# A change to a kernel

A Trainium2 kernel in raw Bass. Each change is traced through the code before it is run; then its result is given, and at the end why.

## The inputs

From the reference program:

~~~python
D_MODEL = 1024
BATCH = 1
SEQ = 256
DEPTH = 1
HEAD_DIM = 64
Q_BLOCK = 128
EPS = 1e-6
NEG = -1e30
FORCE_SCORE = 1e4
SB_HEADS = 8
SB_W = SB_HEADS * HEAD_DIM
NSA_HEADS = 8
NSA_GROUPS = 2
NSA_HPG = NSA_HEADS // NSA_GROUPS
NSA_W = NSA_HEADS * HEAD_DIM
NSA_KV_W = NSA_GROUPS * HEAD_DIM
CMP_LEN = 32
CMP_STRIDE = 16
SEL_BLOCK = 64
SEL_TOPN = 4
WINDOW = 256
HGRN_HEADS = 4
HGRN_DK = 128
HGRN_DV = 128
HGRN_K_W = HGRN_HEADS * HGRN_DK
HGRN_V_W = HGRN_HEADS * HGRN_DV
HGRN_CHUNK = 64
N_BRANCH = 3
IN_SPLITS = (SB_W, SB_W, SB_W, NSA_W, 6 * NSA_KV_W, 3 * NSA_HEADS, HGRN_K_W, HGRN_K_W, HGRN_V_W, HGRN_V_W, N_BRANCH * D_MODEL)
IN_WIDTH = sum(IN_SPLITS)
PEER_HEADS = 8
PEER_NKEYS = 128
PEER_EXPERTS = PEER_NKEYS * PEER_NKEYS
PEER_TOPK = 16
PEER_QDIM = 128
PEER_TOK_CHUNK = 128
DEPTH_2 = 2
N_A_LAYERS = DEPTH_2 // 2
N_B_LAYERS = DEPTH_2 - N_A_LAYERS
D_FF = 256 * ((8 * D_MODEL // 3 + 255) // 256)
CONV_WIDTH = 3
N_HEADS = D_MODEL // (2 * HEAD_DIM)
def setup_inputs(seed=0):
    out = dict(first_inputs(seed))
    for name, value in second_inputs(seed + 1).items():
        if name != "x":
            out[name + "_2"] = value
    return out
def setup_inputs(seed=0):
    import zlib
    import numpy as np
    out = dict(_drawn_inputs(seed))
    spreads = {}
    factors = {'norm_mix': 3.025,
     'norm_ffn': 15.169,
     'hgrn_norm': 6.316,
     'g_kv_2': 3.285,
     'g_subln_2': 50.901,
     'nsa_cmp_pe': 5.588}
    for name, (base, spread) in spreads.items():
        noise = np.random.default_rng([zlib.crc32(name.encode()), seed]).standard_normal(out[name].shape)
        drawn = base * np.exp(spread * noise) if base else spread * noise
        out[name] = jnp.asarray(drawn.astype(out[name].dtype))
    for name, factor in factors.items():
        out[name] = (out[name] * factor).astype(out[name].dtype)
    return out
~~~

## The kernel

This version passes the check below. Parts that the changes do not touch are left out, as marked.

~~~python
from contextlib import ExitStack
import concourse.bass as bass
import concourse.mybir as mybir
import numpy as np
F32, F32R = mybir.dt.float32, mybir.dt.float32r
U32 = mybir.dt.uint32
ALU = mybir.AluOpType
ACT = mybir.ActivationFunctionType
AX = mybir.AxisListType
P = 128
T, D = 256, 1024
TT = T // P
# ... lines 13 to 17 left out
SB_W = NSA_W = HG_W = 512
PAIRS = SB_W // P
# ... lines 20 to 22 left out
HG_HEADS = 4
LEVELS = 8
# ... lines 25 to 30 left out
PE_HEADS, PE_K, PE_KEYS = 8, 16, 128
RING, GROUP = 8, 4
DIAGS = 8
LAMBDA_INIT = 0.8 - 0.6 * float(np.exp(-0.3))
DIFF_HEADS = 8
# ... lines 36 to 40 left out
    def add(name, count, pieces=1, words=PANEL, banks=(0, 1)):
# ... lines 42 to 60 left out
        add(name, 1, banks=())
# ... lines 62 to 72 left out
NP = len(PLAN)
FIRST = {}
for _p, _e in enumerate(PLAN):
    FIRST.setdefault(_e[0], _p)
BANK = [e[3] for e in PLAN]
WORDS = [e[2] for e in PLAN]
LANDED = [16 * sum(PLAN[q][1] for q in range(p % SLOTS, p + 1, SLOTS)) for p in range(NP)]
EVAC = [sum(b is not None for b in BANK[:p]) for p in range(NP + 1)]
# ... lines 81 to 101 left out
def build(nc, io):
    ctx = ExitStack()
    with ctx:
        def sb(name, shape, dt=F32):
            return ctx.enter_context(nc.sbuf_tensor(name, shape, dt))
        def sem(name):
            return ctx.enter_context(nc.semaphore(name))
# ... lines 109 to 120 left out
        cols = sb("cols", [P, 256])
# ... lines 122 to 192 left out
        pe_sc = carve(2, PE_HEADS, PE_KEYS)
# ... lines 194 to 205 left out
        pe_q = arena[:, 0:PE_HEADS * T].rearrange("p (h t) -> p h t", h=PE_HEADS)
# ... lines 207 to 222 left out
        PS = ctx.enter_context(nc.psum_tensor("ps", [P, 4, 512], F32))
        ACC = ctx.enter_context(nc.psum_tensor("acc", [P, 4, 512], F32))
# ... lines 225 to 233 left out
        evacuated = sem("evacuated")
# ... lines 235 to 249 left out
        o_hi, o_lo = sem("o_hi"), sem("o_lo")
        n_blk, n_kc, n_kc_ready = sem("n_blk"), sem("n_kc"), sem("n_kc_ready")
# ... lines 252 to 258 stand in the diff
        m_zero, m_added, m_mul = sem("m_zero"), sem("m_added"), sem("m_mul")
        m_hi, m_lo = sem("m_hi"), sem("m_lo")
        pe_scored, pe_sc_ready = sem("pe_scored"), sem("pe_sc_ready")
# ... lines 262 to 272 left out
        def wait(eng, s, value):
            if not isinstance(value, int) or value > 0:
                eng.wait_ge(s, value)
# ... lines 276 to 375 left out
        def _(pool):
# ... lines 377 to 420 left out
            for l in range(1, LEVELS - 1):
# ... lines 422 to 427 left out
            pool.wait_ge(evacuated, EVAC[FIRST["nsa_q"]])
# ... lines 429 to 434 left out
            peeled(pool, PAIRS, stage)
            pool.wait_ge(sb_out, 2 * PAIRS)
            g.memset(vc, 0.0).then_inc(n_kc_ready, 1)
# ... lines 438 to 444 stand in the diff
            pool.wait_ge(o_lo, 2 * PAIRS)
            g.memset(q_lev, 0.0).then_inc(h_zero, 1)
            g.memset(k_lev, 0.0).then_inc(h_zero, 1)
# ... lines 448 to 452 left out
            spread = {"hg": io["hgrn_norm"], "peer": io["norm_ffn"], "final": io["norm_final"].unsqueeze(0),
# ... lines 454 to 456 left out
            gain_free = {"peer": (h_silu, 5), "final": (gain_used, TT), "p0": (x_updated, X_AT["final"]),
# ... lines 458 to 462 left out
            def load_gain(name):
                pool.wait_ge(*gain_free[name])
                src = spread[name]
# ... lines 466 to 472 stand in the diff
                wait(pool, used[w], PE_K * n + GROUP * (r + 1) - RING)
                own = slice(r * GROUP, (r + 1) * GROUP)
                g.tensor_copy(idx_now[:, w, own], pe_idx[:, bass.ds(n * PE_K + r * GROUP, GROUP)]).then_inc(idx_copied, 1)
# ... lines 476 to 498 left out
                norm_tile("final", t)
                norm_tile("f0", t)
# ... lines 501 to 512 stand in the diff
            post("p1")
            norm("kv")
            post("p2")
            norm("attn")
            load_gain("diff")
            pool.wait_ge(evacuated, EVAC[FIRST["o"]])
# ... lines 519 to 525 left out
            with pool.Fori(1, DIFF_HEADS // 2) as i:
                stage_diff(i)
            norm("diff")
            post("pa")
            norm("f3")
            post("p3")
        @block.scalar
        def _(act):
            def split(p, m=0, i=0):
# ... lines 535 to 537 left out
                nc.scalar.activation(hi[s][:, 0:WORDS[p]], raw[s][:, 0:WORDS[p]], ACT.Copy).then_inc(hi_done, 1)
            def evac(p, out, func=ACT.Copy, scale=1.0, in_=None, m=0, i=0):
                act.wait_ge(panel_used, p + m * i + 1)
                nc.scalar.activation(out, bank(BANK[p]) if in_ is None else in_, func, scale=scale).then_inc(evacuated, 1)
# ... lines 542 to 552 left out
            def norm_rows(name):
# ... lines 554 to 557 left out
                nc.scalar.activation(xn[:, 1, :], x[:, 1, :], ACT.Copy, scale=rstd[:, k, 1:2]).then_inc(rows_ready[1], 1)
            def turn(name, out, gain):
                for b in range((SEND[name] - SBASE[name]) // 2):
# ... lines 561 to 563 left out
                    if gain is None:
                        nc.scalar.activation(out[:, 2 * b:2 * b + 2, :], src, ACT.Copy).then_inc(turned_hi, 2)
# ... lines 566 to 573 left out
            nc.scalar.activation(cols[:, :], bank(3)[:, 0:256], ACT.Copy).then_inc(cols_ready, 1)
# ... lines 575 to 587 left out
            def sb_pair(i):
# ... lines 589 to 594 left out
                for a in range(2):
                    act.wait_ge(sb_turned, 2 * i + a + 1)
                    wait(act, sb_out, 2 * i + a - 1)
                    nc.scalar.activation(sb_pt[a].rearrange("p a b -> p (a b)"), bank(6 + a)[:, 0:3 * P], ACT.Copy).then_inc(sb_pt_ready, 1)
                act.wait_ge(sb_out, 2 * i + 2)
                nc.scalar.activation(oh[:, 0, bass.ds(i, 1), :], bank(3)[:, 0:T].rearrange("p (a t) -> p a t", a=1), ACT.Copy).then_inc(o_hi, 1)
            peeled(act, PAIRS, sb_pair)
            act.wait_ge(o_lo, PAIRS)
# ... lines 603 to 609 left out
            for j, (k_, v_) in enumerate(((n_ksel, n_vsel), (n_kwin, n_vwin))):
# ... lines 611 to 614 left out
                nc.scalar.activation(v_, b[:, T:2 * T].rearrange("p (t n) -> p t n", t=TT), ACT.Copy).then_inc(evacuated, 1)
# ... lines 616 to 620 left out
            nc.scalar.activation(kc[:, 0:N_CMP], bank(2)[:, 0:N_CMP], ACT.Copy)
            nc.scalar.activation(vc[0:N_CMP, 0, :], bank(3)[0:N_CMP, 0:HD], ACT.Copy)
            nc.scalar.activation(vc[0:N_CMP, 1, :], bank(4)[0:N_CMP, 0:HD], ACT.Copy).then_inc(n_kc_ready, 1)
            def nsa_exp(h, a):
                for br in range(2):
                    u = 2 * br + a
                    act.wait_ge(n_max, 2 * h + br + 1)
                    for t in range(TT):
                        nc.scalar.activation(n_sc[u][:, t, :], n_sc[u][:, t, :], ACT.Exp, bias=n_mx[:, u, t:t + 1],
                                             accum_out=n_sum[:, u, t:t + 1]).then_inc(n_exp, 1)
                act.wait_ge(c_shift, h + 1)
                nc.scalar.activation(n_scc[:, a], n_scc[:, a], ACT.Exp).then_inc(c_exp, 1)
            def nsa_turned(h, a):
                wait(act, n_out, h - 1)
                for br in range(2):
                    act.wait_ge(n_turned, 3 * h + br + 1)
                    nc.scalar.activation(n_pt[2 * br + a].rearrange("p a b -> p (a b)"), bank(br)[:, 0:3 * P], ACT.Copy).then_inc(n_pt_ready, 1)
                act.wait_ge(n_turned, 3 * h + 3)
                nc.scalar.activation(n_ptc[0:CPAD, a].rearrange("p t s -> p (t s)"), bank(3)[0:CPAD, 0:TT * P], ACT.Copy).then_inc(n_pt_ready, 1)
            def nsa_out(i):
# ... lines 641 to 654 stand in the diff
            h0 = FIRST["hg"]
            flat = lambda v, j: v[:, 2 * j:2 * j + 2, :].rearrange("p a t -> p (a t)")
            for j in range(2):
# ... lines 658 to 662 left out
                nc.scalar.activation(hg_t.rearrange("p a t -> p (a t)"), bank(BANK[h0 + j]), ACT.Copy).then_inc(evacuated, 1)
# ... lines 664 to 670 left out
            for j in range(2):
# ... lines 672 to 676 left out
                nc.scalar.activation(hg_t, b, ACT.Copy).then_inc(evacuated, 1)
            def hg_head(i):
                act.wait_ge(h_scored, i + 1)
                wait(act, h_out, i)
                nc.scalar.activation(a_x, bank(3)[:, 0:P], ACT.Copy).then_inc(h_cross, 1)
                act.wait_ge(h_out, i + 1)
                nc.scalar.activation(hg_o[:, :, bass.ds(i * P, P)], bank(2)[:, 0:2 * P].rearrange("p (t v) -> p t v", t=TT), ACT.Copy).then_inc(h_o_ready, 1)
# ... lines 684 to 695 left out
            for half in range(2):
                act.wait_ge(m_added, 5 + half)
                nc.scalar.activation(xh[:, 4 * half:4 * half + 4, :], m_t[:, 4 * half:4 * half + 4, :], ACT.Copy).then_inc(m_hi, 1)
            for j in range(4):
                split(FIRST["w_out"] + j + 2)
            act.wait_ge(evacuated, EVAC[FIRST["peer_q"]])
            norm_rows("peer")
            turn("peer", xh, "peer")
            p0 = FIRST["peer_q"]
            for j in range(4):
# ... lines 706 to 715 stand in the diff
                                     accum_out=pe_sum[:, bass.ds(n, 1)]).then_inc(exp_done, 1)
            def weights(n):
                act.wait_ge(u_used, PE_K * (n + 1))
# ... lines 719 to 721 left out
                for k in range(PE_K):
                    wait(act, v_used, PE_K * n + k + 1 - DIAGS)
                    nc.scalar.activation(diag[:, k % DIAGS, :], ident[:, :], ACT.Copy, scale=pe_act[:, k:k + 1]).then_inc(diag_ready, 1)
# ... lines 725 to 731 left out
            def ffn(f):
                p0 = FIRST[f"ffn{f}"]
                last = p0 + 3 * FF_STEPS - 1
                def silu(p, m=0, r=0):
                    act.wait_ge(panel_used, p + m * r + 1)
                    act.wait_ge(evacuated, along(EVAC, p, m, r))
                    nc.scalar.activation(ff_s.rearrange("p f t -> p (f t)"), bank(BANK[p]), ACT.Silu).then_inc(evacuated, 1)
                def upper(p, down_done, m=0, r=0):
                    act.wait_ge(evacuated, along(EVAC, p, m, r) + 2)
                    act.wait_ge(panel_used, down_done)
                    nc.scalar.activation(ah[:, :, :], ff_a, ACT.Copy).then_inc(ff_hi, 1)
# ... lines 743 to 758 left out
            def post(name, panels):
                k, after = NIDX[name], dict(POSTS)[name]
                for t in range(TT):
                    act.wait_ge(*((branch_half, [n for n, _ in POSTS].index(name) + 1) if t == 0 else (panel_used, panels)))
                    act.wait_ge(sumsq[1 - t], k + t)
                    nc.scalar.activation(sq_dump, ACC[:, 2 * t:2 * t + 2, :].rearrange("p b n -> p (b n)"), ACT.Square,
                                         accum_out=ss[:, k, t:t + 1]).then_inc(sumsq[t], 1)
                if after is None:
                    return
                k = NIDX[after]
                act.wait_ge(x_updated, X_AT[name] - 1)
                act.wait_ge(sumsq[1], k)
                nc.scalar.activation(sq_dump, x[:, 0, :], ACT.Square, accum_out=ss[:, k, 0:1]).then_inc(sumsq[0], 1)
                act.wait_ge(rstd_ready[0], k + 1)
                nc.scalar.activation(xn[:, 0, :], x[:, 0, :], ACT.Copy, scale=rstd[:, k, 0:1]).then_inc(rows_ready[0], 1)
                turn(after, xh, after)
# ... lines 775 to 779 left out
            def conv(j):
# ... lines 781 to 786 left out
                nc.scalar.activation(yh[:, bass.ds(2 * j, 2), :], cv_z, ACT.Copy).then_inc(cv_hi, 1)
# ... lines 788 to 804 left out
            post("p2", FIRST["q"])
# ... lines 806 to 811 left out
            def diff_exp(h, b):
                for c in range(2):
                    u = 2 * b + c
                    act.wait_ge(df_max, 2 * h + c + 1)
                    for t in range(TT):
                        nc.scalar.activation(df_sc[u][:, t, :], df_sc[u][:, t, :], ACT.Exp, bias=df_mx[:, u, t:t + 1],
                                             accum_out=df_sum[:, u, t:t + 1]).then_inc(df_exp, 1)
            def diff_turned(h, b):
                act.wait_ge(df_turned, h + 1)
                wait(act, df_out, h - 1)
                nc.scalar.activation(df_pt[b].rearrange("p n t -> p (n t)"), bank(b)[:, 0:3 * P], ACT.Copy).then_inc(df_pt_ready, 1)
            def diff_out(h, b):
                act.wait_ge(df_out, h + 1)
# ... lines 825 to 841 stand in the diff
            post("pa", FIRST["ffn3"])
            ffn(3)
            post("p3", NP)
        @block.vector
        def _(dve):
# ... lines 847 to 897 left out
            dve.wait_ge(evacuated, EVAC[FIRST["nsa_kv"] + 1])
            for w in range(2):
                src = n_cmp[:, w, :].rearrange("p (n l) -> p l n", l=CMP_STRIDE)
                for j in range(2):
                    l0 = j * CMP_STRIDE
                    pe_ = cols[:, 96 + l0:96 + l0 + CMP_STRIDE].unsqueeze(2).to_broadcast([P, CMP_STRIDE, N_CMP])
# ... lines 904 to 907 left out
            dve.wait_ge(evacuated, EVAC[FIRST["hg"]])
            SCORE_LINKS, SCALE_LINKS = 6, 8
# ... lines 910 to 916 left out
            def nsa_scores(h, i, a, before):
                then = nsa_links(before)
                wait(dve, n_turned, 3 * h - 3)
# ... lines 920 to 932 stand in the diff
                v.tensor_tensor(n_scc[:, a], n_scc[:, a], c_mx[:, a, :].unsqueeze(2).to_broadcast([P, TT, CPAD]), ALU.subtract).then_inc(c_shift, 1)
            def nsa_scale(h, i, a, before):
                then = nsa_links(before)
                gate = lambda br: n_gate[:, :, bass.ds(3 * (i + 4 * a) + br, 1)].rearrange("p t o -> p (t o)")
                dve.wait_ge(c_exp, h + 1)
                then(v.tensor_reduce(c_sum[:, a, :], n_scc[:, a], AX.X, ALU.add))
                then(v.reciprocal(c_sum[:, a, :], c_sum[:, a, :]))
                then(v.tensor_tensor(c_sum[:, a, :], c_sum[:, a, :], gate(0), ALU.mult))
                then(v.tensor_tensor(n_scc[:, a], n_scc[:, a], valid_c, ALU.mult))
                v.tensor_tensor(n_scc[:, a], n_scc[:, a], c_sum[:, a, :].unsqueeze(2).to_broadcast([P, TT, CPAD]), ALU.mult).then_inc(c_scaled, 1)
                for br in range(2):
                    u = 2 * br + a
                    dve.wait_ge(n_exp, 4 * h + 2 * br + 2)
                    then(v.reciprocal(n_coef[:, u, :], n_sum[:, u, :]))
                    then(v.tensor_tensor(n_coef[:, u, :], n_coef[:, u, :], gate(1 + br), ALU.mult))
                    for t in range(TT):
                        v.tensor_scalar(n_sc[u][:, t, :], n_sc[u][:, t, :], n_coef[:, u, t:t + 1], None, ALU.mult).then_inc(n_scaled, 1)
            def nsa_out(i):
                dve.wait_ge(o_hi, PAIRS + i + 1)
# ... lines 952 to 968 stand in the diff
            flat = lambda w, j: w[:, 2 * j:2 * j + 2, :].rearrange("p a t -> p (a t)")
            for j in range(2):
                split(h0 + j + 2)
                dve.wait_ge(evacuated, EVAC[h0 + j + 1])
# ... lines 973 to 975 left out
            dve.wait_ge(evacuated, EVAC[h0 + 4])
            v.tensor_scalar(hg_k, hg_f, -1.0, 1.0, ALU.mult, ALU.add).then_inc(h_silu, 1)
            dve.wait_ge(spread_loaded, 16)
            for j in range(2):
                split(h0 + j + 8)
                dve.wait_ge(evacuated, EVAC[h0 + 7 + j])
# ... lines 982 to 986 left out
            def hg_head(i):
# ... lines 988 to 997 left out
                v.tensor_copy(q_lev[:, 0, :], q).then_inc(h_lev, 1)
                v.tensor_copy(k_lev[:, 0, :], k).then_inc(h_lev, 1)
                for l in range(1, LEVELS + 1):
# ... lines 1001 to 1006 left out
                    v.tensor_tensor(qo, half(q, 1), half(f, 1), ALU.mult).then_inc(h_lev, 1)
                    v.tensor_tensor(ko, half(k, 0), half(s, 0), ALU.mult).then_inc(h_lev, 1)
# ... lines 1009 to 1013 left out
                    dve.wait_ge(h_lev, 18 * i + 2 * l + 2)
# ... lines 1015 to 1018 left out
                for t in range(TT):
                    dve.wait_ge(h_scored, i + 1)
                    wait(dve, h_out, i)
                    v.tensor_tensor(a_m[t], ACC[:, 2 * t:2 * t + 2, :].rearrange("p b (l t) -> p (b l) t", t=P), level_mask, ALU.mult).then_inc(h_masked, 1)
            peeled(dve, HG_HEADS, hg_head)
            k = NIDX["hg"]
            heads = lambda w: w.rearrange("p t (h d) -> p (t h) d", d=P)
# ... lines 1026 to 1029 left out
            for t in range(TT):
                own = slice(t * HG_HEADS, (t + 1) * HG_HEADS)
                v.tensor_reduce(ss[:, k, own], sq[:, own, :], AX.X, ALU.add).then_inc(sumsq[t], 1)
            for t in range(TT):
                own = slice(t * HG_HEADS, (t + 1) * HG_HEADS)
# ... lines 1035 to 1039 left out
            def merge(b):
                for half in range(2):
# ... lines 1042 to 1048 left out
                    v.tensor_tensor(m_tmp[half].rearrange("p (b f) t -> p b (f t)", b=2), gm[half].rearrange("p (b f) t -> p b (f t)", b=2),
                                    ACC[:, 2 * half:2 * half + 2, :], ALU.mult).then_inc(m_mul, 1)
# ... lines 1051 to 1057 left out
            for j in range(4):
# ... lines 1059 to 1062 left out
                v.tensor_tensor(xc, xc, bank(BANK[p]).rearrange("p (t n) -> p t n", t=TT), ALU.add).then_inc(evacuated, 1)
            dve.wait_ge(evacuated, EVAC[FIRST["peer_q"]])
            norm_rows("peer")
            turn("peer", xh, xl, "peer")
            dve.wait_ge(turned, XEND["peer"])
            dve.wait_ge(spread_loaded, 16 * 2)
            for t in range(TT):
                dve.wait_ge(rows_ready[t], XIDX["peer"] + 1)
# ... lines 1071 to 1142 left out
                wait(dve, diag_ready, PE_K * n)
                dve.wait_ge(gelu_done, n + 1)
                v.tensor_tensor(pe_act, pe_gate, pe_gelu, ALU.mult).then_inc(act_ready, 1)
# ... lines 1146 to 1158 stand in the diff
            weights(n)
            with dve.Fori(PE_HEADS, UNITS - 1) as n:
                best(n + 1, 1, n + 1 - PE_HEADS)
# ... lines 1162 to 1166 left out
            for t in range(TT):
                dve.wait_ge(v_used, PE_K * PE_HEADS * (t + 1))
                v.tensor_tensor(x[:, t, :], x[:, t, :], ACC[:, 2 * t:2 * t + 2, :].rearrange("p b n -> p (b n)"), ALU.add).then_inc(x_updated, 1)
# ... lines 1170 to 1182 left out
            def ffn(f):
                p0 = FIRST[f"ffn{f}"]
                last = p0 + 3 * FF_STEPS - 1
                def product(p, i, m=0, r=0):
                    dve.wait_ge(evacuated, along(EVAC, p, m, r))
                    dve.wait_ge(panel_used, p + m * r + 1)
                    wait(dve, ff_lo, FF_STEPS * f + i)
                    v.tensor_tensor(ff_a.rearrange("p f t -> p (f t)"), ff_s.rearrange("p f t -> p (f t)"), bank(BANK[p]), ALU.mult)\
                        .then_inc(evacuated, 1)
# ... lines 1192 to 1210 left out
            def post(name):
# ... lines 1212 to 1215 left out
                for t in range(TT):
                    dve.wait_ge(sumsq[t], k + 1)
                    v.tensor_tensor(xn[:, t, :], ACC[:, 2 * t:2 * t + 2, :].rearrange("p b n -> p (b n)"), gb[:, :], ALU.mult).then_inc(gain_used, 1)
# ... lines 1219 to 1234 left out
            def conv(j):
# ... lines 1236 to 1243 left out
                dve.wait_ge(evacuated, along(EVAC, p0 + 2, 3, j))
                dve.wait_ge(panel_used, p0 + 3 * j + 3)
                v.tensor_tensor(cv_u[:, :, CONV_W - 1:], cv_c, bank(BANK[p0 + 2]).rearrange("p (f t) -> p f t", f=2), ALU.mult).then_inc(evacuated, 1)
                dve.wait_ge(evacuated, along(EVAC, p0 + 3, 3, j))
# ... lines 1248 to 1279 left out
            DIFF_SCORE_LINKS, DIFF_MIX_LINKS = 4, 3
# ... lines 1281 to 1287 left out
            def diff_scores(h, b, before):
                then = diff_links(before)
                wait(dve, df_turned, h - 1)
                for c in range(2):
                    u = 2 * b + c
                    dve.wait_ge(df_scored, 2 * h + c + 1)
                    then(v.tensor_tensor(df_sc[u].rearrange("p t s -> p (t s)"), bank(4 + u), causal.rearrange("p t s -> p (t s)"), ALU.add))
                    then(v.tensor_reduce(df_mx[:, u, :], df_sc[u], AX.X, ALU.max))
                    v.tensor_scalar(df_mx[:, u, :], df_mx[:, u, :], -1.0, None, ALU.mult).then_inc(df_max, 1)
            def diff_mix(h, b, before):
                then = diff_links(before)
                p, q = 2 * b, 2 * b + 1
                dve.wait_ge(df_exp, 4 * h + 4)
                then(v.reciprocal(df_r[:, p:q + 1, :], df_sum[:, p:q + 1, :]))
                then(v.tensor_scalar(df_r[:, q, :], df_r[:, q, :], lam, None, ALU.mult))
                v.tensor_scalar(df_sc[p][:, 0, :], df_sc[p][:, 0, :], df_r[:, p, 0:1], None, ALU.mult)
                then(v.tensor_scalar(df_sc[p][:, 1, :], df_sc[p][:, 1, :], df_r[:, p, 1:2], None, ALU.mult))
                for t in range(TT):
# ... lines 1306 to 1321 stand in the diff
            dve.wait_ge(df_o_ready, DIFF_HEADS)
            link(v.tensor_tensor(xn[:, :, :], df_o, df_o, ALU.mult))
            for t in range(TT):
                own = slice(t * DIFF_HEADS, (t + 1) * DIFF_HEADS)
                v.tensor_reduce(ss[:, k, own], heads(xn[:, :, :])[:, own], AX.X, ALU.add).then_inc(sumsq[t], 1)
            dve.wait_ge(spread_loaded, 16 * (SPREAD.index("diff") + 1))
            for t in range(TT):
                own = slice(t * DIFF_HEADS, (t + 1) * DIFF_HEADS)
                o = heads(df_o)[:, own]
                dve.wait_ge(rstd_ready[t], k + 1)
                link(v.tensor_tensor(o, o, rstd[:, k, own].unsqueeze(2).to_broadcast([P, DIFF_HEADS, P]), ALU.mult))
                v.tensor_tensor(o, o, gb[:, 0:P].unsqueeze(1).to_broadcast([P, DIFF_HEADS, P]), ALU.mult).then_inc(rows_ready[t], 1)
# ... lines 1334 to 1336 left out
            post("pa")
            ffn(3)
            post("p3")
        @block.tensor
        def _(pe):
            def mm(out, l, r, first, last):
                return nc.tensor.matmul(out, l, r, start=first, stop=last)
            def begin(p, m=0, i=0):
                pe.wait_ge(lo_done, p + m * i + 1)
                if BANK[p] is not None:
                    wait(pe, evacuated, along(EVAC, p, m, i) - 1)
# ... lines 1348 to 1354 left out
            def feature_tile(p, f, out, kt=KD, rh=xh, rl=xl, stream=None):
                wh, wl = views(p, kt)
                c = slice(f * P, (f + 1) * P)
                for k in range(kt):
                    if stream:
                        pe.wait_ge(turned_lo, SBASE[stream] + k + 1)
# ... lines 1361 to 1368 left out
            def panel_a(p, m=0, i=0, stream=None):
                begin(p, m, i)
                for f in range(2):
                    last = feature_tile(p, f, bank(BANK[p])[:, f * T:(f + 1) * T], stream=None if f else stream)
                last.then_inc(panel_used, 1)
# ... lines 1374 to 1400 left out
            def sb_pair(i):
# ... lines 1402 to 1418 left out
                for a in range(2):
# ... lines 1420 to 1423 left out
                    mm(bank(3)[r, P:T], v_st[:, 1, r], sb_pt[a][:, 2, :], False, True).then_inc(sb_out, 1)
# ... lines 1425 to 1429 left out
            for j in range(2):
# ... lines 1431 to 1434 left out
                for t in range(TT):
                    last = token_tile(p, t, b[:, T + t * P:T + (t + 1) * P], slice(P, 2 * P))
# ... lines 1437 to 1440 left out
            pe.wait_ge(o_lo, PAIRS)
            for g in range(2):
                r = slice(g * HD, (g + 1) * HD)
                for l in range(CMP_LEN):
                    mm(bank(2)[r, 0:N_CMP], wcmp_k[r, l, :], cmp_blk[r, 0, l, :], l == 0, l == CMP_LEN - 1)
                for l in range(CMP_LEN):
                    last = mm(bank(3 + g)[0:N_CMP, 0:HD], cmp_blk[r, 1, l, :], wcmp_v[r, l, :], l == 0, l == CMP_LEN - 1)
            last.then_inc(n_kc, 1)
            pe.wait_ge(n_kc_ready, 3)
            pe.wait_ge(evacuated, EVAC[FIRST["hg"]])
            def nsa_scores(h, i, a):
                pe.wait_ge(n_staged, i + 1)
                r = slice(a * HD, (a + 1) * HD)
                for br, key in enumerate((n_ksel, n_kwin)):
                    wait(pe, n_max, 2 * h - 3 + br)
# ... lines 1456 to 1469 stand in the diff
                    pe.wait_ge(n_scaled, 4 * h + 2 * br + 2)
                    for n, (t, s) in enumerate(((0, 0), (1, 0), (1, 1))):
                        last = nc.tensor.transpose(bank(br)[:, n * P:(n + 1) * P], n_sc[2 * br + a][:, t, s * P:(s + 1) * P], ident[:, :])
                    last.then_inc(n_turned, 1)
                pe.wait_ge(c_scaled, h + 1)
                for t in range(TT):
                    last = nc.tensor.transpose(bank(3)[0:CPAD, t * P:(t + 1) * P], n_scc[:, a, t, :], ident[:, :])
                last.then_inc(n_turned, 1)
            def nsa_sum(h, i, a):
                pe.wait_ge(n_pt_ready, 3 * h + 3)
                if a == 0:
                    wait(pe, o_lo, PAIRS + i)
                r = slice(a * HD, (a + 1) * HD)
                for t in range(TT):
                    out = bank(2)[r, t * P:(t + 1) * P]
                    mm(out, vc[0:CPAD, a, :], n_ptc[0:CPAD, a, t, :], True, False)
                    for br, val in enumerate((n_vsel, n_vwin)):
                        pt = n_pt[2 * br + a]
                        for s in range(t + 1):
                            last = mm(out, val[:, s, r], pt[:, t + s, :], False, br == 1 and s == t)
# ... lines 1490 to 1528 stand in the diff
                    pe.wait_ge(h_masked, 2 * i + t + 1)
                    out = bank(2)[:, t * P:(t + 1) * P]
                    for l in range(LEVELS):
                        last = mm(out, a_m[t][:, l, :], hg_i[:, t, bass.ds(i * P, P)], l == 0, l == LEVELS - 1 and t == 0)
                pe.wait_ge(h_cross, i + 1)
                mm(out, a_x, hg_i[:, 0, bass.ds(i * P, P)], False, True).then_inc(h_out, 1)
# ... lines 1535 to 1537 left out
            def merge(b):
                for half in range(2):
                    p = FIRST["merge"] + 3 * half
                    for j in range(2):
                        panel_a(p + j, 6, b)
# ... lines 1543 to 1546 left out
                    for f in range(4):
                        last = feature_tile(p + 2, f, ACC[:, 2 * half + f // 2, (f % 2) * T:(f % 2 + 1) * T], PAIRS, rh, rl)
                    last.then_inc(panel_used, 1)
            peeled(pe, 3, merge)
            pe.wait_ge(m_lo, 2)
# ... lines 1552 to 1567 stand in the diff
                        slot = k % RING
                        pe.wait_ge(diag_ready, PE_K * n + k + 1)
                        pe.wait_ge(v_landed[slot], 16 * (PE_K // RING * n + k // RING + 1))
                        for half in range(2):
                            last = mm(ACC[:, 2 * t + half, :], diag[:, k % DIAGS, :], v_ring[slot][:, half * 512:(half + 1) * 512],
                                      first and k == 0, final and k == PE_K - 1)
                        last.then_inc(v_used, 1)
                n0 = t * PE_HEADS
                expert_sums(n0, first=True)
                with pe.Fori(n0 + 1, n0 + PE_HEADS - 1) as n:
                    expert_sums(n)
                expert_sums(n0 + PE_HEADS - 1, final=True)
# ... lines 1580 to 1639 left out
            def diff_scores(h, b):
                pe.wait_ge(df_staged, 2 * h + 2)
                for c in range(2):
                    u, r = 2 * b + c, slice(c * HD, (c + 1) * HD)
                    wait(pe, df_max, 2 * h - 3 + c)
                    for t in range(TT):
                        last = mm(bank(4 + u)[:, t * T:(t + 1) * T], df_qs[r, b, t * P:(t + 1) * P], df_ks[r, b, :], True, True)
                    last.then_inc(df_scored, 1)
            def diff_turn(h, b):
                pe.wait_ge(df_mixed, 2 * h + 2)
                wait(pe, df_pt_ready, h - 1)
                for n, (t, s) in enumerate(((0, 0), (1, 0), (1, 1))):
                    last = nc.tensor.transpose(bank(b)[:, n * P:(n + 1) * P], df_sc[2 * b][:, t, s * P:(s + 1) * P], ident[:, :])
                last.then_inc(df_turned, 1)
            def diff_values(h, b):
                pe.wait_ge(df_pt_ready, h + 1)
                wait(pe, df_o_ready, h - 1)
                out = bank(2 + b)
                val = lambda s: df_v[:, s, bass.ds(h * P, P)]
                mm(out[:, 0:P], df_pt[b][:, 0, :], val(0), True, True)
                mm(out[:, P:2 * P], df_pt[b][:, 1, :], val(0), True, False)
# ... lines 1661 to 1678 stand in the diff
            turn_after("pa")
            ffn(3)
def kernel(**inputs):
# ... lines 1682 to 1693 left out
~~~

## The check

Each version is built for the chip and then run in the instruction-level simulator with its race detector on. The run must end, and the outputs must be finite and agree with the reference within bounds. A version can fail by a data race, a semaphore race, a deadlock, NaN or inf, wrong values, a read of memory that it has not written, or a refusal by the build. The simulator fills memory that was never written with NaN and refuses most reads of bytes that still belong to an earlier tile.

## Change 1, to the kernel above

~~~diff
--- before.py
+++ after.py
@@ -252,7 +252,7 @@
         n_staged, n_scored, n_biased, n_max = sem("n_staged"), sem("n_scored"), sem("n_biased"), sem("n_max")
         n_exp, n_scaled, n_turned, n_pt_ready, n_out = sem("n_exp"), sem("n_scaled"), sem("n_turned"), sem("n_pt_ready"), sem("n_out")
         n_chain = sem("n_chain")
-        c_shift, c_exp, c_scaled = sem("c_shift"), sem("c_exp"), sem("c_scaled")
+        c_scored, c_shift, c_exp, c_scaled = sem("c_scored"), sem("c_shift"), sem("c_exp"), sem("c_scaled")
         h_silu, h_ones, h_lev, h_chain = sem("h_silu"), sem("h_ones"), sem("h_lev"), sem("h_chain")
         h_scored, h_masked, h_cross, h_out, h_o_ready = sem("h_scored"), sem("h_masked"), sem("h_cross"), sem("h_out"), sem("h_o_ready")
         h_zero = sem("h_zero")
@@ -438,7 +438,7 @@
             g.memset(kc, 0.0).then_inc(n_kc_ready, 1)
             pool.wait_ge(evacuated, EVAC[FIRST["hg"]])
             def stage_nsa(i):
-                wait(pool, n_scored, 6 * i)
+                wait(pool, c_scored, 2 * i)
                 g.tensor_copy(nq_st, n_q[:, bass.ds(i, 1), :].rearrange("p a t -> p (a t)")).then_inc(n_staged, 1)
             peeled(pool, PAIRS, stage_nsa)
             pool.wait_ge(n_out, 2 * PAIRS)
@@ -466,7 +466,7 @@
                 g.dma_start(gb[:, 0:src.shape[1]], src.partition_broadcast(P).rearrange("p a n -> p (a n)")).then_inc(spread_loaded, 16)
             load_gain("peer")
             norm("peer")
-            pool.wait_ge(pe_scored, TT)
+            pool.wait_ge(pe_scored, PE_HEADS // 2 + 1)
             tables_, rings, landed, used = ([io[w].rearrange("a e d -> (a e) d") for w in ("peer_u", "peer_v")], (u_ring, v_ring),
                                             (u_landed, v_landed), (u_used, v_used))
             def gather(w, n, r, count):
@@ -501,12 +501,12 @@
             def post(name):
                 load_gain(name)
                 norm(name)
-            post("p0")
             g.memset(cv_u, 0.0).then_inc(cv_pad, 1)
             table(g.memset(causal, 0.0))
             select(causal, [[P, TT], [-1, T]], 0, 1, ALU.is_ge, NEG)
             for k, nm in enumerate(("lambda_q1_2", "lambda_k1_2", "lambda_q2_2", "lambda_k2_2")):
                 g.dma_start(lam_in[:, k, :], io[nm].partition_broadcast(P).rearrange("p a n -> p (a n)")).then_inc(lam_loaded, 16)
+            post("p0")
             norm("conv")
             post("pc")
             norm("f1")
@@ -641,14 +641,15 @@
                 act.wait_ge(n_out, 2 * i + 2)
                 nc.scalar.activation(oh[:, 1, bass.ds(i, 1), :], bank(2)[:, 0:T].rearrange("p (a t) -> p a t", a=1), ACT.Copy).then_inc(o_hi, 1)
             def nsa_pair(i, more):
-                nsa_exp(2 * i + 1, 1)
-                nsa_turned(2 * i, 0)
                 if not isinstance(i, int) or i > 0:
                     nsa_out(i - 1)
+                for a in range(2):
+                    nsa_turned(2 * i + a, a)
                 if more:
-                    nsa_exp(2 * i + 2, 0)
-                nsa_turned(2 * i + 1, 1)
-            nsa_exp(0, 0)
+                    for a in range(2):
+                        nsa_exp(2 * i + 2 + a, a)
+            for a in range(2):
+                nsa_exp(a, a)
             skewed(act, PAIRS, nsa_pair)
             nsa_out(PAIRS - 1)
             act.wait_ge(o_lo, 2 * PAIRS)
@@ -706,10 +707,11 @@
                 if j < 3:
                     split(p0 + j + 2)
                 evac(p0 + j, pe_q[:, 2 * j:2 * j + 2, :].rearrange("p h t -> p (h t)"))
-            act.wait_ge(pe_scored, 1)
-            for a in range(2):
-                nc.scalar.activation(pe_sc[:, a].rearrange("p h k -> p (h k)"),
-                                     ACC[:, 2 * a:2 * a + 2, :].rearrange("p b n -> p (b n)"), ACT.Copy).then_inc(pe_sc_ready, 1)
+                act.wait_ge(pe_scored, j + 1)
+                own = slice(j % 2 * 2 * P, (j % 2 + 1) * 2 * P)
+                for a in range(2):
+                    nc.scalar.activation(pe_sc[:, a, 2 * j:2 * j + 2, :].rearrange("p h k -> p (h k)"), ACC[:, 2 * a + j // 2, own],
+                                         ACT.Copy).then_inc(pe_sc_ready, 1)
             def best_exp(n):
                 act.wait_ge(best_ready, n + 1)
                 nc.scalar.activation(pe_exp[:, bass.ds(n * PE_K, PE_K)], pe_best, ACT.Exp, bias=pe_nb,
@@ -825,17 +827,16 @@
                 nc.scalar.activation(df_o[:, :, bass.ds(h * P, P)], bank(2 + b)[:, 0:TT * P].rearrange("p (t e) -> p t e", t=TT),
                                      ACT.Copy).then_inc(df_o_ready, 1)
             def diff_pair(i, more):
-                diff_exp(2 * i + 1, 1)
-                diff_turned(2 * i, 0)
-                if not isinstance(i, int) or i > 0:
-                    diff_out(2 * i - 1, 1)
+                for b in range(2):
+                    diff_turned(2 * i + b, b)
                 if more:
-                    diff_exp(2 * i + 2, 0)
-                diff_turned(2 * i + 1, 1)
-                diff_out(2 * i, 0)
-            diff_exp(0, 0)
+                    for b in range(2):
+                        diff_exp(2 * i + 2 + b, b)
+                for b in range(2):
+                    diff_out(2 * i + b, b)
+            for b in range(2):
+                diff_exp(b, b)
             skewed(act, DIFF_HEADS // 2, diff_pair)
-            diff_out(DIFF_HEADS - 1, 1)
             turn("diff", xh, None)
             for j in range(4):
                 split(FIRST["o"] + j + 2)
@@ -920,13 +921,12 @@
                 slope = slopes[:, bass.ds(i + 4 * a, 1)]
                 for br in range(2):
                     u = 2 * br + a
-                    dve.wait_ge(n_scored, 3 * h + br + 1)
+                    dve.wait_ge(n_scored, 2 * h + br + 1)
                     then(v.scalar_tensor_tensor(out=n_sc[u].rearrange("p t s -> p (t s)"), in0=dist.rearrange("p t s -> p (t s)"),
                                                 scalar=slope, in1=bank(4 + 2 * a + br), op0=ALU.mult, op1=ALU.add))
                     then(v.tensor_reduce(n_mx[:, u, :], n_sc[u], AX.X, ALU.max))
                     v.tensor_scalar(n_mx[:, u, :], n_mx[:, u, :], -1.0, None, ALU.mult).then_inc(n_max, 1)
-                dve.wait_ge(n_scored, 3 * h + 3)
-                wait(dve, n_pt_ready, 3 * h - 3)
+                dve.wait_ge(c_scored, h + 1)
                 then(v.scalar_tensor_tensor(out=n_scc[:, a].rearrange("p t c -> p (t c)"), in0=dist_c.rearrange("p t c -> p (t c)"), scalar=slope,
                                             in1=bank(3)[:, T:T + TT * CPAD], op0=ALU.mult, op1=ALU.add))
                 then(v.tensor_reduce(c_mx[:, a, :], n_scc[:, a], AX.X, ALU.max))
@@ -952,17 +952,17 @@
                 v.tensor_tensor(ol[:, 1, bass.ds(i, 1), :], bank(2)[:, 0:T].rearrange("p (a t) -> p a t", a=1),
                                 oh[:, 1, bass.ds(i, 1), :].bitcast(F32), ALU.subtract).then_inc(o_lo, 1)
             def nsa_pair(i, more):
-                c = SCORE_LINKS + 2 * (SCORE_LINKS + SCALE_LINKS) * i
-                nsa_scores(2 * i + 1, i, 1, c)
-                nsa_scale(2 * i, i, 0, c + SCORE_LINKS)
+                c = 2 * SCORE_LINKS + 2 * (SCORE_LINKS + SCALE_LINKS) * i
+                for a in range(2):
+                    nsa_scale(2 * i + a, i, a, c + a * SCALE_LINKS)
                 if not isinstance(i, int) or i > 0:
                     nsa_out(i - 1)
-                c = c + SCORE_LINKS + SCALE_LINKS
+                c = c + 2 * SCALE_LINKS
                 if more:
-                    nsa_scores(2 * i + 2, i + 1, 0, c)
-                    c = c + SCORE_LINKS
-                nsa_scale(2 * i + 1, i, 1, c)
-            nsa_scores(0, 0, 0, 0)
+                    for a in range(2):
+                        nsa_scores(2 * i + 2 + a, i + 1, a, c + a * SCORE_LINKS)
+            for a in range(2):
+                nsa_scores(a, 0, a, a * SCORE_LINKS)
             skewed(dve, PAIRS, nsa_pair)
             nsa_out(PAIRS - 1)
             h0 = FIRST["hg"]
@@ -1146,13 +1146,14 @@
             dve.wait_ge(pe_sc_ready, 2)
             best(0, 0, 0)
             best(1, 0, 1)
+            dve.wait_ge(pe_sc_ready, PE_HEADS)
             dots(0, 0)
             weights(0)
             with dve.Fori(1, PE_HEADS - 1) as n:
                 best(n + 1, 0, n + 1)
                 dots(n, 0)
                 weights(n)
-            dve.wait_ge(pe_scored, TT)
+            dve.wait_ge(pe_scored, PE_HEADS // 2 + 1)
             n = PE_HEADS - 1
             best(n + 1, 1, 0)
             dots(n, 0)
@@ -1306,16 +1307,16 @@
                     v.scalar_tensor_tensor(out=df_sc[p][:, t, :], in0=df_sc[q][:, t, :], scalar=df_r[:, q, t:t + 1], in1=df_sc[p][:, t, :],
                                            op0=ALU.mult, op1=ALU.add).then_inc(df_mixed, 1)
             def diff_pair(i, more):
-                c = DIFF_SCORE_LINKS + 2 * (DIFF_SCORE_LINKS + DIFF_MIX_LINKS) * i
-                diff_scores(2 * i + 1, 1, c)
-                diff_mix(2 * i, 0, c + DIFF_SCORE_LINKS)
-                c = c + DIFF_SCORE_LINKS + DIFF_MIX_LINKS
+                c = 2 * DIFF_SCORE_LINKS + 2 * (DIFF_SCORE_LINKS + DIFF_MIX_LINKS) * i
+                for b in range(2):
+                    diff_mix(2 * i + b, b, c + b * DIFF_MIX_LINKS)
+                c = c + 2 * DIFF_MIX_LINKS
                 if more:
-                    diff_scores(2 * i + 2, 0, c)
-                    c = c + DIFF_SCORE_LINKS
-                diff_mix(2 * i + 1, 1, c)
+                    for b in range(2):
+                        diff_scores(2 * i + 2 + b, b, c + b * DIFF_SCORE_LINKS)
             dve.wait_ge(tables, N_TABLES + 2)
-            diff_scores(0, 0, 0)
+            for b in range(2):
+                diff_scores(b, b, b * DIFF_SCORE_LINKS)
             skewed(dve, DIFF_HEADS // 2, diff_pair)
             k = NIDX["diff"]
             heads = lambda w: w.rearrange("p t (h e) -> p (t h) e", e=P)
@@ -1456,14 +1457,14 @@
                     for t in range(TT):
                         last = mm(bank(4 + 2 * a + br)[:, t * T:(t + 1) * T], nq_st[r, t * P:(t + 1) * P], key[r, :], True, True)
                     last.then_inc(n_scored, 1)
-            def nsa_cmp_scores(h, a):
+            def nsa_cmp_scores(h, i, a):
                 r = slice(a * HD, (a + 1) * HD)
                 wait(pe, c_shift, h)
-                wait(pe, n_pt_ready, 3 * h - 6)
+                wait(pe, n_pt_ready, 6 * i)
                 for t in range(TT):
                     c = T + t * CPAD
                     last = mm(bank(3)[:, c:c + CPAD], nq_st[r, t * P:(t + 1) * P], kc[r, 0:CPAD], True, True)
-                last.then_inc(n_scored, 1)
+                last.then_inc(c_scored, 1)
             def nsa_turn(h, a):
                 wait(pe, n_pt_ready, 3 * h)
                 for br in range(2):
@@ -1490,39 +1491,36 @@
                 last.then_inc(n_out, 1)
             def nsa_pair(i, more):
                 if more:
-                    nsa_scores(2 * i + 2, i + 1, 0)
-                if not isinstance(i, int) or i > 0:
-                    nsa_sum(2 * i - 1, i - 1, 1)
+                    for a in range(2):
+                        nsa_scores(2 * i + 2 + a, i + 1, a)
+                for a in range(2):
+                    nsa_turn(2 * i + a, a)
                 if more:
-                    nsa_cmp_scores(2 * i + 2, 0)
-                nsa_turn(2 * i, 0)
+                    nsa_cmp_scores(2 * i + 2, i + 1, 0)
+                for a in range(2):
+                    nsa_sum(2 * i + a, i, a)
                 if more:
-                    nsa_scores(2 * i + 3, i + 1, 1)
-                nsa_sum(2 * i, i, 0)
-                if more:
-                    nsa_cmp_scores(2 * i + 3, 1)
-                nsa_turn(2 * i + 1, 1)
+                    nsa_cmp_scores(2 * i + 3, i + 1, 1)
             for a in range(2):
                 nsa_scores(a, 0, a)
-                nsa_cmp_scores(a, a)
+                nsa_cmp_scores(a, 0, a)
             skewed(pe, PAIRS, nsa_pair)
-            nsa_sum(2 * PAIRS - 1, PAIRS - 1, 1)
             h0 = FIRST["hg"]
             for j in range(4):
                 panel_a(h0 + j)
             for j in range(4, 8):
                 panel_b(h0 + j)
             def hg_head(i):
-                pe.wait_ge(h_lev, 18 * i + 18)
-                wait(pe, h_masked, 2 * i)
-                wait(pe, h_cross, i)
                 if isinstance(i, int):
                     pe.wait_ge(evacuated, EVAC[FIRST["merge"]])
                     pe.wait_ge(o_lo, 2 * PAIRS)
-                for t in range(TT):
-                    for l in range(LEVELS):
+                for l in range(LEVELS):
+                    pe.wait_ge(h_lev, 18 * i + 2 * l + 2)
+                    for t in range(TT):
                         c = slice(t * P, (t + 1) * P)
                         mm(ACC[:, 2 * t + l // 4, (l % 4) * P:(l % 4 + 1) * P], k_lev[:, l, c], q_lev[:, l, c], True, True)
+                pe.wait_ge(h_lev, 18 * i + 18)
+                wait(pe, h_cross, i)
                 mm(bank(3)[:, 0:P], k_x, q_x, True, True).then_inc(h_scored, 1)
                 wait(pe, h_o_ready, i)
                 for t in range(TT):
@@ -1552,16 +1550,23 @@
             for j in range(4):
                 panel_b(FIRST["w_out"] + j)
             turn("peer", xn)
-            for j in range(4):
-                panel_a(FIRST["peer_q"] + j, stream=None if j else "peer")
-            pe.wait_ge(evacuated, EVAC[FIRST["ffn0"]])
-            for t in range(TT):
-                for h in range(PE_HEADS):
+            def peer_scores(out, t, heads):
+                for h in heads:
                     for a in range(2):
                         r = slice(a * HD, (a + 1) * HD)
-                        last = mm((PS if t else ACC)[:, 2 * a + h // 4, (h % 4) * P:(h % 4 + 1) * P], pe_q[r, h, t * P:(t + 1) * P], cols[r, P:2 * P], True, True)
+                        last = mm(out[:, 2 * a + h // 4, (h % 4) * P:(h % 4 + 1) * P], pe_q[r, h, t * P:(t + 1) * P], cols[r, P:2 * P], True, True)
                 last.then_inc(pe_scored, 1)
-            pe.wait_ge(pe_sc_ready, 2)
+            def first_scores(j):
+                pe.wait_ge(evacuated, EVAC[FIRST["peer_q"]] + j + 1)
+                wait(pe, pe_sc_ready, 2 * j)
+                peer_scores(ACC, 0, (2 * j, 2 * j + 1))
+            for j in range(4):
+                panel_a(FIRST["peer_q"] + j, stream=None if j else "peer")
+                if j:
+                    first_scores(j - 1)
+            first_scores(3)
+            peer_scores(PS, 1, range(PE_HEADS))
+            pe.wait_ge(pe_sc_ready, PE_HEADS)
             for t in range(TT):
                 def expert_sums(n, first=False, final=False):
                     for k in range(PE_K):
@@ -1661,18 +1666,15 @@
                 mm(out[:, P:2 * P], df_pt[b][:, 2, :], val(1), False, True).then_inc(df_out, 1)
             def diff_pair(i, more):
                 if more:
-                    diff_scores(2 * i + 2, 0)
-                if not isinstance(i, int) or i > 0:
-                    diff_values(2 * i - 1, 1)
-                diff_turn(2 * i, 0)
-                if more:
-                    diff_scores(2 * i + 3, 1)
-                diff_values(2 * i, 0)
-                diff_turn(2 * i + 1, 1)
-            diff_scores(0, 0)
-            diff_scores(1, 1)
+                    for b in range(2):
+                        diff_scores(2 * i + 2 + b, b)
+                for b in range(2):
+                    diff_turn(2 * i + b, b)
+                for b in range(2):
+                    diff_values(2 * i + b, b)
+            for b in range(2):
+                diff_scores(b, b)
             skewed(pe, DIFF_HEADS // 2, diff_pair)
-            diff_values(DIFF_HEADS - 1, 1)
             turn("diff", df_o)
             pe.wait_ge(turned_lo, SEND["diff"])
             project("o", xh, xl)
~~~

### Trace

1. Hunks in order.
- Semaphores: `c_scored` is new.
- Pool `stage_nsa`: waits `c_scored` 2i instead of `n_scored` 6i, guarding `nq_st`.
- Pool peer: waits `pe_scored` 5 instead of 2.
- Pool `post("p0")`: moved behind the `cv_u` and `causal` fills and the `lam_in` DMAs.
- ACT NSA: pair order regrouped.
- ACT peer: four pieces of `pe_sc` copied out of ACC, eight increments.
- ACT diff: regrouped.
- DVE NSA scores: new counts, `n_pt_ready` wait gone. DVE NSA pair regrouped.
- DVE peer: waits `pe_sc_ready` 2 then 8, and `pe_scored` 5.
- DVE diff: regrouped.
- PE NSA: `nsa_cmp_scores` takes i; pair regrouped (banks 0-7).
- PE `hg_head`: level-major, `h_masked` wait gone (ACC, `q_lev`, `k_lev`).
- PE peer: scores interleaved with panels.
- PE diff: regrouped.

2. Staging of `nq_st`. The prologue issues scores 0, cmp 0, scores 1, cmp 1, so `c_scored` reaches 2 after every reader of pair 0. Stage 1 waits 2 and stage 2 waits 4. In pair 0, cmp 2 and cmp 3 take it to 4. The last reader of each staged pair is always its second cmp, and matmuls complete in program order. No overwrite is early.

3. Counts of `n_scored`. Each head now gives 2. Head 0 waits 1, 2; head 3 waits 7, 8; head 7 waits 15, 16 of 16. The PE score order is 0,1,2,3..., matching `2 * h + br + 1`.

4. Does bank 3 collide now that DVE lost `wait(dve, n_pt_ready, 3 * h - 3)`? Heads 2 and 3 need `c_scored` 3 and 4, whose matmuls follow `wait(pe, n_pt_ready, 6 * i)` = 6, so ACT has finished both bank-3 reads of pair 0. ACT reads bank 3 next after turn 2, which needs `c_scaled` 3. DVE runs `nsa_scores(3)` before `nsa_scale(2)`, so its read of head 3 is over. For head 1, turn 0 needs `c_scaled` 1, issued after `nsa_scores(1)`. Between cmp 2 and cmp 3 stands `wait(pe, c_shift, h)` = 3. Bank 3 is separated by these waits.

5. NSA cycle search, pair 0.
- PE scores 2 needs `n_staged` 2 (pool, `c_scored` 2) and `n_max` 1, 2; scores 3 needs 3, 4. All come from the prologue.
- Turns 0 and 1 need scale 0 and 1, which need exp 0 and 1 from the ACT prologue.
- cmp 2 needs `c_shift` 2 and `n_pt_ready` 6; ACT turned 0 and 1 need no `n_out`.
- Sum 0 and sum 1 need `n_pt_ready` 3 and 6.
- cmp 3 needs `c_shift` 3. DVE scores 2 needs `n_turned` 3 and `c_scored` 3, both earlier on PE.
- Pair 1: sum 2 needs `o_lo` PAIRS+1. ACT opens with `nsa_out(0)` on `n_out` 2, and DVE reaches its out after scale 2 and 3, whose exps end ACT pair 0.
- Last pair: no scores; sums 6 and 7 give `n_out` 8, which the trailing `nsa_out` takes.
The order is live.

6. NSA buffers. `n_sc[u]` of head 2 is written after `n_turned` 3. `n_mx` and `n_sum` are reused after scale 0, which waited `n_exp` 4. `n_pt[a]` for head 2 waits `n_out` 1. Links: scores have 2+2+2 = 6, scale 4+4 = 8. Prologue bases are 0, 6; pair i starts at 12+28i, uses +0, +8, then scores at +16, +22, ending at +28. The bases agree with the next pair.

7. `hg_head` without `wait(pe, h_masked, 2 * i)`. For i = 1, level 0 needs `h_lev` 20. DVE makes increments 19 and 20 after the two mask reads of head 0 in its own strict FIFO, so those reads of ACC are over. The remaining levels need 22 up to 34, and the cross matmul 36. Each level adds two: `2 * l + 2` matches the DVE's own `18 * i + 2 * l + 2`. The destination indices of levels 1 to 7 are left out; the printed count fits level l in iteration l, with iteration 8 for the cross operand. For i = 0, evacuations and `o_lo` are awaited before ACC. Every matmul is start/stop alone, so reordering t and l breaks no accumulation. `h_scored` still follows all of them.

8. Peer copies. Piece j = 3 holds heads 6, 7: PE writes bank 2a+1 of ACC, columns 256:512; ACT reads `2 * a + j // 2` = 2a+1, `own` = 256:512, into `pe_sc[:, a, 6:8, :]`. Shapes are [P,256] both sides. j = 0, 1, 2 give banks 2a, 2a, 2a+1 and halves 0, 1, 0. Is PE writing a bank ACT reads? Piece 1 waits `pe_sc_ready` 2, piece 3 waits 6, so each earlier copy is done. Expert sums wait 8 before overwriting ACC.

9. Peer liveness. PE order: panel 0, panel 1, scores 0, panel 2, scores 1, panel 3, scores 2, scores 3, tile 1. ACT at j = 0 has split p0+2 and evacuated piece 0 before waiting `pe_scored` 1; panel 1's split came from the `w_out` loop. Panel 3's split is at ACT j = 1, after `pe_scored` 1, which precedes panel 3. `begin` for panel 2 needs evacuation 1, present. Scores 3 waits evacuation 4, so tile 1 may overwrite PS. `pe_scored` ends at 5 = 8//2+1, matching pool and DVE.

10. DVE `best(0, 0, 0)` and `best(1, 0, 1)` at `pe_sc_ready` 2: both halves a of heads 0 and 1 are present, since ACT does a = 0, 1 inside j = 0. Other heads land in different bytes, and 8 is awaited before later heads. The body of `best` is left out, as is where `carve` puts `pe_sc`, now written while panels still read `xh`; nothing printed shows an overlap.

11. Moved `post("p0")`. At the new place the pool has passed `norm_tile("f0", t)` for both tiles, hence expert sums and `x_updated` of the peer part are past. `cv_u` and `causal` are now filled while ffn0 runs. `causal` also has to survive the later ffn stages up to diff attention, so it cannot share their bytes. `cv_u` against ffn0's buffers cannot be decided: its placement is left out. Fewer waits precede these instructions, so no cycle arises.

12. Diff attention. Head 2 scores need `df_max` 1, 2 and head 3 needs 3, 4, all in the prologue. Turns 0 and 1 need mixes 0 and 1, fed by exps 0 and 1. DVE scores 2 and 3 need `df_turned` 1, 2. ACT reaches out 0 after exp 3, which needs scores 3, already issued at the top of the pair. Values 2 needs `df_o_ready` 1, given in pair 0. `df_pt[b]` for head 2 waits `df_out` 1; bank b waits `df_pt_ready` 1. Bases: 0, 4, then 8+14i with +0, +3, +6, +10, ending +14. The last pair gives `df_out` and `df_o_ready` 8. `stage_diff` is left out; PE issues both heads' scores of a pair before the next pair's staging is needed.

13. Weighing: no fault follows from the printed lines. The riskiest new access is PE's write to ACC in `hg_head` without `h_masked`, closed by `pe.wait_ge(h_lev, 18 * i + 2 * l + 2)` over DVE's FIFO. What stays open is placement: early `cv_u` memset and early `pe_sc`, a data race if they overlap live bytes. The forecast is a pass.

Verdict before the run: it passes the check (chance of passing: 76 in 100).

### Result

The version passed the check.

## Why change 1 passed

A near version failed with a data race:

~~~text
PsumBankConflict: PSUM bank conflict (core 0): DVE READ(ps) and the earlier PE WRITE(ps) both use PSUM bank 3, partitions 0-31, and nothing orders them: the earlier instruction is PE instruction #887 and engine DVE is only synchronized with PE instructions through #879.
Prior Instruction I-6255 :  PE Matmult out=[dt.float32@ps_set+1664:[[2048, 16], [1, 128]]] in=[dt.float32@ident_set:[[128, 128], [1, 128]], dt.float32@arena_set+14064:[[16944, 128], [1, 16]]] start_tensor_calc=True stop_tensor_calc=True is_transpose=True tile_size=(128, 32) tile_position=(0, 0)  update:S[n_turned]++1
[cut]
~~~

From that version to this one (the hunks that bear on the fault; one other is left out):

~~~diff
--- before.py
+++ after.py
@@ -253,5 +253,5 @@
         n_exp, n_scaled, n_turned, n_pt_ready, n_out = sem("n_exp"), sem("n_scaled"), sem("n_turned"), sem("n_pt_ready"), sem("n_out")
         n_chain = sem("n_chain")
-        c_shift, c_exp, c_scaled = sem("c_shift"), sem("c_exp"), sem("c_scaled")
+        c_scored, c_shift, c_exp, c_scaled = sem("c_scored"), sem("c_shift"), sem("c_exp"), sem("c_scaled")
         h_silu, h_ones, h_lev, h_chain = sem("h_silu"), sem("h_ones"), sem("h_lev"), sem("h_chain")
         h_scored, h_masked, h_cross, h_out, h_o_ready = sem("h_scored"), sem("h_masked"), sem("h_cross"), sem("h_out"), sem("h_o_ready")
@@ -922,10 +922,10 @@
                 for br in range(2):
                     u = 2 * br + a
-                    dve.wait_ge(n_scored, 3 * h + br + 1)
+                    dve.wait_ge(n_scored, 2 * h + br + 1)
                     then(v.scalar_tensor_tensor(out=n_sc[u].rearrange("p t s -> p (t s)"), in0=dist.rearrange("p t s -> p (t s)"),
                                                 scalar=slope, in1=bank(4 + 2 * a + br), op0=ALU.mult, op1=ALU.add))
                     then(v.tensor_reduce(n_mx[:, u, :], n_sc[u], AX.X, ALU.max))
                     v.tensor_scalar(n_mx[:, u, :], n_mx[:, u, :], -1.0, None, ALU.mult).then_inc(n_max, 1)
-                dve.wait_ge(n_scored, 3 * h + 3)
+                dve.wait_ge(c_scored, h + 1)
                 then(v.scalar_tensor_tensor(out=n_scc[:, a].rearrange("p t c -> p (t c)"), in0=dist_c.rearrange("p t c -> p (t c)"), scalar=slope,
                                             in1=bank(3)[:, T:T + TT * CPAD], op0=ALU.mult, op1=ALU.add))
@@ -1465,5 +1465,5 @@
                     c = T + t * CPAD
                     last = mm(bank(3)[:, c:c + CPAD], nq_st[r, t * P:(t + 1) * P], kc[r, 0:CPAD], True, True)
-                last.then_inc(n_scored, 1)
+                last.then_inc(c_scored, 1)
             def nsa_turn(h, a):
                 wait(pe, n_pt_ready, 3 * h)
~~~

The regrouped PE order is where this could most easily have broken. The prologue takes heads 0 and 1 through main and compressed scores. Pair 0 then issues main scores 2 and 3, turns 0 and 1, and only then compressed scores 2.

The near version counts both kinds on `n_scored`. The prologue gives 6, scores 2 give 7 and 8, scores 3 give 9 and 10, and compressed scores 2 give 11. DVE head 2 waits `3 * h + 3` = 9, which the first increment of scores 3 meets. Its read of `bank(3)` then depends only on `n_turned` 3, the end of turn 0.

The message fits. The PE write updates `n_turned`, and offset 1664 is 3 x 512 + 128, the second compressed transpose in bank 3. The gap from #879 to #887 is 8, likely turn 1's 3 + 3 + 2 transposes.

The passing version increments `c_scored` only after compressed scores, and DVE waits `dve.wait_ge(c_scored, h + 1)` = 3. Compressed scores 2 follow turn 1 in PE order and `wait(pe, n_pt_ready, 6 * i)` = 6. The deciding rule, from code and message: a part-way count on a shared semaphore can name another event once the increment order changes. The PSUM page gives the collision rule per bank and quadrant.

On a chip. No chip run of this version is shown, and a pass in the simulator leaves that open.

The trace in hindsight. The forecast was right. Step 4 decided it: `c_scored` 3 and 4 stand behind `n_pt_ready` 6, so the DVE reads of bank 3 come after both turns. Step 3 recounted `n_scored` at two per head. Neither step says why a shared count would fail, and step 13 ranks the `hg_head` write to ACC above bank 3, the place where the near version broke.

Steps 7, 10, 11 and 12 rest partly on left-out lines. For this simulator run, the pass settles the doubts over level indices, `pe_sc` and `cv_u` placement, and `stage_diff`.

To carry over. When a change reorders one engine's issue and two kinds of work share a semaphore, recount which instruction brings each awaited value. Check above all the waits that guard a PSUM bank which either kind of work uses.
